# A change to a kernel

A Trainium2 kernel in Tile. Each change is traced through the code before it is run; then its result is given, and at the end why.

## The inputs

From the reference program:

~~~python
D_MODEL = 1024
BATCH = 1
SEQ = 256
DEPTH = 2
DN_HEADS = 4
DN_HEAD_DIM = 128
DN_WIDTH = DN_HEADS * DN_HEAD_DIM
DN_CONV = 4
DN_CHUNK = 64
SWA_HEADS = 8
SWA_HEAD_DIM = 64
SWA_WIDTH = SWA_HEADS * SWA_HEAD_DIM
DILATED_CONFIGS = ((128, 1), (512, 4), (2048, 16))
ATTN_BLOCK = 128
ROPE_THETA = 500000.0
ROPE_DIM = SWA_HEAD_DIM // 4
D_MIX = DN_WIDTH + SWA_WIDTH
IN_SPLITS = (3 * DN_WIDTH, DN_WIDTH, DN_HEADS, DN_HEADS, SWA_WIDTH, SWA_WIDTH, SWA_WIDTH)
IN_WIDTH = sum(IN_SPLITS)
D_FF = 2816
FFN_CONV = 3
NORM_EPS = 1e-6
DEPTH_2 = 1
HEAD_DIM = D_MODEL // 16
GLA_HEADS = 4
GLA_DK = HEAD_DIM // 2
GLA_DV = HEAD_DIM
GLA_GATE_RANK = 16
GLA_GATE_TAU = 16.0
GLA_CHUNK = 64
CONV_CH = 4 * HEAD_DIM
CONV_GROUPS = 4
CONV_WIDTH = 31
DIFF_HEADS = 4
DIFF_D = HEAD_DIM
Q_BLOCK = 128
D_MIX_2 = GLA_HEADS * GLA_DV + CONV_CH + DIFF_HEADS * 2 * DIFF_D
N_IN = sum(IN_SPLITS_2)
N_GROUPS = 4
EXPERTS_PER_GROUP = 4
N_EXPERTS = N_GROUPS * EXPERTS_PER_GROUP
TOP_K = 2
def setup_inputs(seed=0):
    out = dict(first_inputs(seed))
    for name, value in second_inputs(seed + 1).items():
        if name != "x":
            out[name + "_2"] = value
    return out
def setup_inputs(seed=0):
    import zlib
    import numpy as np
    out = dict(_drawn_inputs(seed))
    spreads = {}
    factors = {'post_ffn_norm': 2.752,
     'mix_norm_g_2': 5.645,
     'gla_gate_b_2': 8.0,
     'gla_norm_g_2': 42.7,
     'conv_b_2': 29.059,
     'conv_norm_g_2': 200.0,
     'conv_norm_b_2': 200.0,
     'diff_qnorm_g_2': 8.0,
     'diff_knorm_g_2': 8.0,
     'diff_lq2_2': 8.0,
     'diff_lk2_2': 8.0,
     'diff_subln_g_2': 153.756,
     'ffn_norm_g_2': 16.119,
     'router_group_b_2': 109.532,
     'router_expert_b_2': 135.128}
    for name, (base, spread) in spreads.items():
        noise = np.random.default_rng([zlib.crc32(name.encode()), seed]).standard_normal(out[name].shape)
        drawn = base * np.exp(spread * noise) if base else spread * noise
        out[name] = __import__('jax').numpy.asarray(drawn.astype(out[name].dtype))
    for name, factor in factors.items():
        out[name] = (out[name] * factor).astype(out[name].dtype)
    return out
~~~

## The kernel

This version passes the check below. Parts that the changes do not touch are left out, as marked.

~~~python
import math
from contextlib import ExitStack
import numpy as np
import concourse.bass as bass
import concourse.tile as tile
from concourse import mybir
from concourse._compat import with_exitstack
F32 = mybir.dt.float32
F32R = mybir.dt.float32r
I32 = mybir.dt.int32
AF = mybir.ActivationFunctionType
OP = mybir.AluOpType
AX = mybir.AxisListType
P = 128
S = 256
NT = 2
D = 1024
KT = 8
L1 = 2
FT = 22
START = 3
GENG = (1, 1)
ALT0 = 1
ALT1 = 0
LATE1 = 4
LATE2 = 4
LATEF = 4
ORDERF = (4, 5, 6, 7, 8, 0, 1, 9, 10, 11, 2, 3, *range(12, 22))
DEPTH = 4
EARLY = 0
WR = 5
WH = 5
RING = 7
MORE = (None,) * 5 + ("grow", "hres")
AFTER = 4
KPOOL = ()
GAT = 1
XPOOL = 0
CUT0 = ((0, 512),)
CUT1 = ((512, 768), (768, 1024))
YUP = True
RSQ = (1.0, -0.5, 0.37499722695340487, -0.3125009091063101, 0.27502146815610246, -0.24676164253236588)
PIECES = 4
LAG = True
LAGW = 1
LAGN = 3
EVAC = (0, 1, 2, 3, 4, 5, 6, 7)
LAGB = None
LAGT = 0
LAGK = 7
LAGE = 2
POOLED0 = 0
FIRST = 1
BK0 = (4, 5)
BK1 = (4, 5)
RSW = 1
PS1 = (2, 0, 3, 1)
PSF = (2, 0, 3, 1)
WARM = 8
IDLE_R = 8
IDLE = 6
ORDER2 = "L0D1QG"
OUT2 = (4, 5, 6, 7, 2, 3, 0, 1)
POOLED = 5
POOL1 = 0
POOL2 = 0
POOLF = 0
NEG = -3.0e38
EPS = 1e-6
LAM_INIT = 0.8 - 0.6 * math.exp(-0.3 * 0)
C_ID, C_LE, C_GT = 0, 128, 256
C_DB, C_DC, C_CB = 384, 768, 1152
C_COS, C_SIN = 1536, 1552
C_IDX = 1568
C_IO = C_IDX + 8
C_GM = C_IO + 128
C_N = C_GM + 7 * 128
M_T, M_G = 0, 7 * 64
M_N = 7 * 64 + 7 * 128
A_PM, A_PF, A_DC, A_DO, A_FC, A_FB, A_N = 0, 8, 16, 64, 65, 197, 241
B_MN, B_FN, B_CW, B_CB, B_CG, B_CBB, B_GN, B_DQ, B_DK, B_SL, B_N = 0, 8, 16, 78, 80, 82, 84, 85, 86, 87, 88
def _constants():
    p = np.arange(128)[:, None]
    f = np.arange(128)[None, :]
    c = np.zeros((128, C_N), np.float32)
    c[:, C_ID:C_ID + 128] = p == f
    c[:, C_LE:C_LE + 128] = p <= f
    c[:, C_GT:C_GT + 128] = p > f
    for col, (i, j) in ((0, (p, f)), (128, (p + 128, np.arange(256)[None, :]))):
        n = j.shape[1]
        dist = i - j
        mult = np.where(dist >= 0, (dist <= 128) * 1.0 + (dist % 4 == 0) + (dist % 16 == 0), 0.0)
        c[:, C_DB + col:C_DB + col + n] = np.where(mult > 0, 0.0, NEG)
        c[:, C_DC + col:C_DC + col + n] = mult
        c[:, C_CB + col:C_CB + col + n] = np.where(dist >= 0, 0.0, NEG)
    pos = np.arange(S, dtype=np.float32)
    inv = np.float32(500000.0) ** (-np.arange(0, 16, 2, dtype=np.float32) / np.float32(16))
    ang = (pos[:, None] * inv[None, :]).astype(np.float32)
    for t in range(NT):
        c[:, C_COS + 8 * t:C_COS + 8 * t + 8] = np.cos(ang[t * 128:(t + 1) * 128])
        c[:, C_SIN + 8 * t:C_SIN + 8 * t + 8] = np.sin(ang[t * 128:(t + 1) * 128])
    m = np.zeros((128, M_N), np.float32)
    for lv in range(7):
        s = 1 << lv
        blk, mid = f // (2 * s), (f // (2 * s)) * 2 * s + s
        same = (p // (2 * s)) == blk
        gm = np.where(f >= mid, (p >= mid) & (p <= f), (p > f) & (p < mid)) & same
        c[:, C_GM + 128 * lv:C_GM + 128 * lv + 128] = gm
        cols = np.arange(64)[None, :]
        m[:, M_T + 64 * lv:M_T + 64 * lv + 64] = (p // (2 * s) == cols // s) & (p % (2 * s) >= s)
        m[:, M_G + 128 * lv:M_G + 128 * lv + 128] = same & (p % (2 * s) < s) & (f % (2 * s) >= s)
# ... lines 112 to 117 left out
    def cols(a):
        return a.reshape(-1, 128).T
    def chan(w, c0):
        return w.reshape(KT, 128, -1)[:, :, c0:c0 + 128].transpose(1, 0, 2).reshape(128, 1024)
    def tok(w):
        return w.reshape(4, 2, 128, 512).transpose(0, 2, 1, 3).reshape(4, 128, 1024)
    def narrow(w):
        return w.reshape(KT, 128, -1).transpose(1, 0, 2).reshape(128, -1)
# ... lines 126 to 180 left out
SM_ALOG, SM_DT, SM_RB, SM_LQ, SM_LK, SM_N = 0, 8, 16, 36, 164, 292
class Weave:
    def __init__(self):
        self.now = 0.0
        self.chains = []
    def add(self, gen):
        self.chains.append([gen, 0.0, None])
    def run(self, filler):
        while True:
            moved = False
            for c in self.chains:
                if c[2] is not None and not c[2]():
                    continue
                if c[1] > self.now:
                    continue
                moved = True
                c[2] = None
                try:
                    r = next(c[0])
                except StopIteration:
                    self.chains.remove(c)
                    break
                if callable(r):
                    c[2] = r
                else:
                    self.now += r[0]
                    c[1] = self.now + r[1]
                break
            if moved:
                continue
            if filler is not None:
                try:
                    r = next(filler)
                except StopIteration:
                    filler = None
                    continue
                if r is not None:
                    self.now += r
                    continue
            t = [c[1] for c in self.chains if c[2] is None or c[2]()]
            if not t:
                assert filler is None and not self.chains, "the chains wait for each other"
                return
            self.now = max(self.now, min(t))
@with_exitstack
def emit(ctx, tc, A, out, stop=None, dbg=None):
    nc = tc.nc
    V, SC, G, T = nc.vector, nc.scalar, nc.gpsimd, nc.tensor
    H = 4
    cp = ctx.enter_context(tc.tile_pool(name="cp", bufs=1))
    wp = ctx.enter_context(tc.tile_pool(name="wp", bufs=5))
    psp = ctx.enter_context(tc.tile_pool(name="psp", bufs=1, space=bass.MemoryType.PSUM))
    xp = ctx.enter_context(tc.tile_pool(name="xp", bufs=1))
    cm = ctx.enter_context(tc.tile_pool(name="cm", bufs=3))
# ... lines 235 to 238 left out
    def nm(s):
        cnt[0] += 1
        return f"{s}_{cnt[0]}"
    def bank(i):
        return psp.tile([P, 512], F32, name=nm(f"b{i}"), tag=f"b{i}")
    def tmp(shape, dt=F32, tag="t", bufs=None):
        return pools["cm" if tag in common else "xp" if tag in lasting else "tp"].tile(shape, dt, name=nm(tag), tag=tag, bufs=bufs)
# ... lines 246 to 249 left out
    def phase(n=0):
        share[:] = n, 0
        st = ExitStack()
        pools["tp"] = st.enter_context(tc.tile_pool(name=nm("tp"), bufs=3))
        return st
    def tap(name, ap):
        if dbg and name in dbg:
            nc.sync.dma_start(dbg[name], ap)
    cst = cp.tile([P, C_GM], F32, name="cst")
    nc.scalar.dma_start(cst[:, :C_LE], A["cst"][:, :C_LE])
    gain0 = cp.tile([P, 8], F32, name="gain0")
    nc.scalar.dma_start(gain0, A["par"][0, :, A_PM:A_PM + 8])
    x = cp.tile([P, NT, D], F32, name="x")
    for c in (slice(0, D // 2), slice(D // 2, D)):
        nc.sync.dma_start(x[:, 0, c], A["x"][0, :, c])
    par = cp.tile([P, L1, A_N], F32, name="par")
    msk = cp.tile([P, M_N], mybir.dt.int8, name="msk")
    par2 = cp.tile([P, B_N], F32, name="par2")
    small = cp.tile([P, SM_N], F32, name="small")
    ones = cp.tile([P, 128], F32, name="ones")
    G.memset(ones, 1.0)
    ones1 = ones[:, 0:1]
    SC.activation(tmp([P, 1], tag="ssum"), ones1, AF.Square)
    warm = bank(7)
    for _ in range(WARM):
        T.matmul(warm[:, 0:128], ones, ones, start=True, stop=True)
    ident = cst[:, C_ID:C_ID + 128]
    le = cst[:, C_LE:C_LE + 128]
    gt = cst[:, C_GT:C_GT + 128]
    gtr = cp.tile([P, 128], F32R, name="gtr")
    def late_loads():
        nc.sync.dma_start(cst[:, C_LE:], A["cst"][:, C_LE:C_GM])
        SC.copy(gtr, gt)
        nc.sync.dma_start(par, A["par"].rearrange("l p n -> p l n"))
        nc.sync.dma_start(small, A["small"].to_broadcast([P, SM_N]))
        nc.sync.dma_start(par2, A["par2"])
        for c0, c1 in ((0, 672), (672, M_N)):
            mf = tmp([P, 672], tag="at", bufs=2)
            nc.sync.dma_start(mf[:, :c1 - c0], A["msk"][:, c0:c1])
            G.tensor_copy(msk[:, c0:c1], mf[:, :c1 - c0])
    def tr(o, i):
        return T.transpose(o, i, ident[:i.shape[0], :i.shape[0]]).ins
    def rsqrt(o, v):
        shp = list(v.shape)
        b = tmp(shp, tag="rsq_b")
        a = tmp(shp, tag="rsq_a")
        V.tensor_scalar(o.bitcast(I32), v.bitcast(I32), -0.5, 1597463007.0, op0=OP.mult, op1=OP.add)
        for _ in range(3):
            V.tensor_tensor(a, o, o, op=OP.mult)
            V.scalar_tensor_tensor(b, a, -0.5, v, op0=OP.mult, op1=OP.mult)
            V.scalar_tensor_tensor(o, b, 1.5, o, op0=OP.add, op1=OP.mult)
# ... lines 301 to 313 left out
    def low(l, src, h, eng):
        n = PIECES if eng is G else 1
        w = src.shape[-1] // n
        for i in range(n):
            c = slice(i * w, (i + 1) * w)
            eng.tensor_tensor(l[..., c], src[..., c], h[..., c].bitcast(F32), op=OP.subtract)
    def split(h, l, src, gain=None, eng=V):
        if gain is None:
            SC.copy(h, src)
            low(l, src, h, eng)
        else:
            i = SC.activation(h, src, AF.Identity, scale=gain)
            j = V.scalar_tensor_tensor(l, src, gain, h.bitcast(F32), op0=OP.mult, op1=OP.subtract)
            return i.ins, j.ins
    more = []
    def raw_tile():
        if more:
            more.append(more.pop(0))
            if more[-1]:
                return tmp([P, 1024], tag=more[-1], bufs=1)
        return wp.tile([P, 1024], F32, name=nm("wr"), tag="wr", bufs=WR)
    def weight(ap, eng=None, first=False, raw=None, to=None):
# ... lines 336 to 342 left out
        h, l = to or (wp.tile([P, 1024], F32R, name=nm("wh"), tag="wh", bufs=WH),
                      wp.tile([P, 1024], F32R, name=nm("wl"), tag="wl", bufs=WH))
        if first:
# ... lines 346 to 348 left out
            return h, l
        last = gate.pop() if gate else None
        with tc.issue_after(last) if last else ExitStack():
            heads[:] = [SC.copy(h, raw).ins]
        low(l, raw, h, eng)
        return h, l
    def narrow_w(ap, n):
        raw = tmp([P, KT, n], tag="nr", bufs=1)
        nc.sync.dma_start(raw, ap.rearrange("p (k c) -> p k c", k=KT))
        hl = tmp([P, KT, 2, n], F32R, tag="nh", bufs=1)
        split(hl[:, :, 0], hl[:, :, 1], raw)
        return hl.rearrange("p k j c -> p k (j c)")
    def narrow_gen(p, w, xT):
        xh, xl = xT
        n = w.shape[2]
        for k in range(KT):
            T.matmul(p[:n, :S], w[:, k, :], xh[:, k, :], start=k == 0, stop=False)
            T.matmul(p[:n // 2, :S], w[:, k, :n // 2], xl[:, k, :], start=False, stop=k == KT - 1)
            if k % 4 == 3:
                yield 0.9
    def mm3(o, ah, al, bh, bl, start, stop):
        T.matmul(o, ah, bh, start=start, stop=False)
        T.matmul(o, ah, bl, start=False, stop=False)
        T.matmul(o, al, bh, start=False, stop=stop)
    def xT_tiles(tag="x"):
        return (tmp([P, KT, S], F32R, tag=tag + "h", bufs=1), tmp([P, KT, S], F32R, tag=tag + "l", bufs=1))
    def square_sum(src, n):
        ss = tmp([P, 2], tag="ss")
        for i in range(2):
            junk = tmp([P, 512], tag="half")
            SC.activation(junk, src(i), AF.Square, accum_out=ss[:, i:i + 1])
        return ss
    def rows_in(t, xT, a, g, gain, done):
        xh, xl = xT
        yield lambda: ("out", t) in done and (t == 0 or g is not None or ("w", START) in done)
        after = tc.issue_after(heads[0]) if t and g is None else ExitStack()
        if g is not None:
            residual(t, a, g)
# ... lines 387 to 391 left out
        for k in range(KT):
            last = tr(at[k], x[:, t, k * 128:(k + 1) * 128])
        if g is None and t == 0:
            idle = bank(7)
            for _ in range(IDLE):
                last = turn(last, idle[:, 0:128], ones, ones, start=True, stop=True)
        ins = []
        with after:
            for k in EVAC if g is not None else range(KT):
                ins.append(split(xh[:, k, t * 128:(t + 1) * 128], xl[:, k, t * 128:(t + 1) * 128],
# ... lines 402 to 407 left out
    def row_scales(nv, done, lag):
        rv, hv, R = nv
        for t in range(NT):
            yield lambda: ("x", max(t, RSW)) in done
            with ExitStack() as st:
                for i in ([marks[t if LAGT is None else LAGT][LAGK]] if lag is None else [marks[1][-1]] if lag else []):
                    for j in i[:LAGE]:
                        st.enter_context(tc.issue_after(j))
                r = rsqrt1(square_sum(lambda i: x[:, t, i * 512:(i + 1) * 512], 2), 1.0 / D, rv[:, t:t + 1])
            G.tensor_scalar(hv[:, t:t + 1], r, 0.5, None, op0=OP.mult)
# ... lines 418 to 420 left out
            p = bank(4 + t)
            T.matmul(p[:, 0:128], ones, dg, start=True, stop=True)
            SC.copy(R[:, t * 128:(t + 1) * 128], p[:, 0:128])
            yield (0.2, 3.1)
            done.add(("r", t))
    def boundary(xT, nv, a, row_ap, gain, done, lag=0):
        g = post_norm_rows(row_ap) if row_ap is not None else None
        return [rows_in(t, xT, a, g, gain, done) for t in range(NT)] + [row_scales(nv, done, lag)]
    def norm_values():
        return tmp([P, NT], tag="rv", bufs=2), tmp([P, NT], tag="rv", bufs=2), tmp([P, S], tag="rows", bufs=1)
    def wait(done, key):
        while key not in done:
            yield None
    def post_norm_rows(row_ap):
        g = tmp([P, 2, 512], tag="grow", bufs=1)
        for n in range(2):
            nc.sync.dma_start(g[:, n], row_ap[:, n * 512:(n + 1) * 512].to_broadcast([P, 512]))
        return [g[:, n] for n in range(2)]
    def residual(t, a, g):
        ss = square_sum(lambda n: a[t][n], 2)
        for n in range(2):
            V.tensor_tensor(a[t][n], a[t][n], g[n], op=OP.mult)
        r = rsqrt1(ss, 1.0 / D)
        for n in range(2):
            ns = slice(n * 512, (n + 1) * 512)
            V.scalar_tensor_tensor(x[:, t, ns], a[t][n], r, x[:, t, ns], op0=OP.mult, op1=OP.add)
    def chan_gen(p, w, xT):
        wh, wl = (a.rearrange("p (k c) -> p k c", k=KT) for a in w)
        xh, xl = xT
        n = wh.shape[2]
        for k in range(KT):
            mm3(p[:n, :S], wh[:, k, :], wl[:, k, :], xh[:, k, :], xl[:, k, :], k == 0, k == KT - 1)
            if k % 2:
                yield 0.66
    def tok_gen(a, chunks, xT):
        xh, xl = xT
        for kk in range(4):
            wh, wl = (v.rearrange("p (k c) -> p k c", k=2) for v in weight(chunks[kk]))
            for k2 in range(2):
                k = kk * 2 + k2
                for t in range(NT):
                    sl = slice(t * 128, (t + 1) * 128)
                    mm3(a[t], xh[:, k, sl], xl[:, k, sl], wh[:, k2, :], wl[:, k2, :], k == 0, k == KT - 1)
                    yield 0.65
# ... lines 465 to 467 left out
        def part(j, kk, t):
            if (j, kk) not in ws:
                ws[j, kk] = [v.rearrange("p (k c) -> p k c", k=2) for v in (
                    ahead.pop(0) if ahead else weight(chunks[j][kk], G if len(ws) < (POOLED0 if mid else POOLED) else None, mid and len(ws) < FIRST))]
                if mid:
                    done.add(("w", len(ws)))
            wh, wl = ws[j, kk]
            for k2 in range(2):
                k = kk * 2 + k2
                sl = slice(t * 128, (t + 1) * 128)
                mm3(ps[j][t], xh[:, k, sl], xl[:, k, sl], wh[:, k2, :], wl[:, k2, :], k == 0, k == KT - 1)
# ... lines 479 to 499 left out
    def out_gen(a, chunks, mT, order, ready, held, late_k):
        xh, xl = mT
        def part(k, t, w):
            wh, wl = w
            sl = slice(t * 128, (t + 1) * 128)
            for n in range(2):
                ns = slice(n * 512, (n + 1) * 512)
                mm3(a[t][n], xh[:, k, sl], xl[:, k, sl], wh[:, ns], wl[:, ns], k == order[0], k == order[-1])
        for i, k in enumerate(order):
# ... lines 509 to 516 left out
            else:
                held.append(lambda k=k, w=w: part(k, 1, w))
    def turn(last, o, w, m, **kw):
        with tc.issue_after(last) if last is not None else ExitStack():
            return T.matmul(o, w, m, **kw).ins
    def scores(ps, qks):
        last = None
        for c0, c1, q0 in ((0, 128, 0), (128, 384, 128)):
            for p, (qT, kT) in zip(ps, qks):
                last = turn(last, p[:, c0:c1], qT[:, q0:q0 + 128], kT[:, 0:c1 - c0], start=True, stop=True)
    def probs(p, bias, n):
        sm = tmp([P, 384], tag="sm", bufs=n)
        mx = tmp([P, 2], tag="mx")
        V.tensor_tensor_reduce(sm[:, 0:128], p[:, 0:128], bias[:, 0:128], 1.0, NEG, op0=OP.add, op1=OP.max,
                               accum_out=mx[:, 0:1])
        V.tensor_tensor_reduce(sm[:, 128:384], p[:, 128:384], bias[:, 128:384], 1.0, NEG, op0=OP.add, op1=OP.max,
                               accum_out=mx[:, 1:2])
        nmx = tmp([P, 2], tag="nmx")
        V.tensor_scalar(nmx, mx, -0.125, None, op0=OP.mult)
        return sm, nmx
    QT = ((0, 128), (128, 384))
    def transpose_probs(b, sm):
        p = bank(b)
        for c in range(3):
            tr(p[:, c * 128:(c + 1) * 128], sm[:, c * 128:(c + 1) * 128])
        o = tmp([P, 384], tag="pT", bufs=3)
        SC.copy(o, p[:, :384])
        return o
    def mix_values(os, pTs, vs):
        last = None
        for c, i, p0, start, stop in ((0, 0, 0, True, True), (128, 0, 128, True, False), (128, 1, 256, False, True)):
            for o, pT, v in zip(os, pTs, vs):
                last = turn(last, o[:, c:c + 128], v[i], pT[:, p0:p0 + 128], start=start, stop=stop)
    def silu_half(o, h, tag, n):
        th = tmp([P, n], tag=tag)
        SC.activation(th, h, AF.Tanh)
        V.scalar_tensor_tensor(o, th, 1.0, h, op0=OP.add, op1=OP.mult)
    def silu_tok(a, n, o, hr):
        h = tmp([P, n], tag="half")
        SC.activation(h, a, AF.Identity, scale=hr)
        th = tmp([P, n], tag="half")
        SC.activation(th, h, AF.Tanh)
        V.scalar_tensor_tensor(o, th, 1.0, h, op0=OP.add, op1=OP.mult)
    def head_norm(o, nh, w, c=None, post=None):
        head_norms([o], nh, w, c, post)
# ... lines 562 to 579 left out
    def finish(held, done):
        for f in held:
            f()
            yield 1.3
        if held:
            done.add(("out", 1))
        held.clear()
    def mixer1(l, before, held, a0):
# ... lines 588 to 591 left out
        def second_rows():
            nc.sync.dma_start(x[:, 1, :], A["x"][1])
            done.add(("out", 1))
# ... lines 595 to 609 left out
            def nb():
                fb[0] += 1
                return bank(fb[0] % 3)
            yield from finish(held, done)
            ps = [[bank(PS1[0]), bank(PS1[1])], [bank(PS1[2]), bank(PS1[3])]]
            def end(gi):
                for t in range(NT):
                    SC.activation(toks[gi][t], ps[gi][t], AF.Identity, scale=rv[:, t:t + 1])
                done.add("qk"[gi])
# ... lines 619 to 658 left out
        def conv(p, j, dst):
            q = tmp([P, S], tag="cr", bufs=2)
            V.tensor_tensor(q, p[:, :S], R, op=OP.mult)
            y = tmp([P, S], tag="cy")
            SC.activation(y, q, AF.Identity, scale=half[:, 4 * j + 3:4 * j + 4])
            for d in (1, 2, 3):
                V.scalar_tensor_tensor(y[:, d:], q[:, :S - d], half[:, 4 * j + 3 - d:4 * j + 4 - d], y[:, d:],
                                       op0=OP.mult, op1=OP.add)
            silu_half(dst, y, "cth", S)
# ... lines 668 to 716 left out
        def delta(gi):
            hs = (2 * gi, 2 * gi + 1)
            hsl = slice(2 * gi, 2 * gi + 2)
            A_, B_ = 3 + gi, 5
# ... lines 721 to 735 left out
            TT = tmp([P, NT, 2, 128], tag="TT", bufs=2)
            RR = tmp([P, NT, 2, 128], tag="RR", bufs=2)
# ... lines 738 to 788 left out
            def step_p(lv):
                s = 1 << lv
                pq = bank(A_)
                tv = TTu.rearrange("p u (b j s) -> p u b j s", j=2, s=s)
                for u in range(4):
                    T.matmul(pq[:, u * 64:(u + 1) * 64], atu[:, u, 0, :], tv[:, u, :, 0, :], start=True, stop=True)
                pn = tmp([P, 4, 64], tag="pn")
                SC.activation(pn, pq[:, :256].rearrange("p (h s) -> p h s", h=4), AF.Copy, scale=-1.0)
                return pq, tv, pn
            def step_r():
                rp = bank(B_)
                for u in range(4):
                    tr(rp[:, u * 128:(u + 1) * 128], TTu[:, u, :])
                V.tensor_copy(RRu, rp.rearrange("p (h s) -> p h s", h=4))
# ... lines 803 to 846 left out
            def two(p, c0, pairs):
                for hh in range(2):
                    for n, (x_, y_) in enumerate(pairs):
                        T.matmul(p[:, c0 + hh * 128:c0 + (hh + 1) * 128], x_(hh), y_(hh), start=n == 0,
                                 stop=n == len(pairs) - 1)
                return p[:, c0:c0 + 256].rearrange("p (h s) -> p h s", h=2)
# ... lines 853 to 864 left out
            oc = two(p1, 0, [(lambda h: xc[:, h, 1, :], lambda h: y1[:, h, :])])
            o1 = two(p1, 256, [(lambda h: at[:, 0, h, 1, :], lambda h: y1[:, h, :])])
            V.tensor_tensor(o2a, oc, ee[:, 1, hsl, None].to_broadcast([P, 2, 128]), op=OP.mult)
            SC.copy(od[0][:, hsl, :], o1)
            yield (1.3, 0.1)
            p2 = bank(B_)
# ... lines 871 to 873 left out
            p1 = bank(A_)
            o2 = two(p1, 0, [(lambda h: at[:, 1, h, 1, :], lambda h: y2[:, h, :])])
            V.tensor_tensor(od[1][:, hsl, :], o2, o2a, op=OP.add)
            head_norm(od[1][:, hsl, :], 2, 128, cq[:, 1, :])
            yield (0.43, 4.0)
# ... lines 879 to 972 left out
        def down(i, ah, al, w, ts):
            wh, wl = w
            for t in ts:
                sl = slice(t * 128, (t + 1) * 128)
                for n in range(2):
                    ns = slice(n * 512, (n + 1) * 512)
                    mm3(a[t][n], ah[:, sl], al[:, sl], wh[:, ns], wl[:, ns], i == order[0], i == order[-1])
        def down_any(i, ah, al):
            if i == order[0]:
                a[0][:] = [bank(0), bank(1)]
                a[1][:] = [bank(6), bank(7)]
            w = weight(A["down"][l, i])
            if i < FT - LATEF:
                down(i, ah, al, w, (0, 1))
            else:
                down(i, ah, al, w, (0,))
                late.append(lambda: down(i, ah, al, w, (1,)))
        def conv(j, p, rows=None):
            if rows is not None:
                q = tmp([P, S], tag="fq", bufs=4)
                V.tensor_tensor(q, p, rows, op=OP.mult)
                p = q
            u = tmp([P, S], tag="fu", bufs=4)
            cw = pl[:, A_FC + 3 * j:A_FC + 3 * j + 3]
            SC.activation(u, p, AF.Identity, scale=cw[:, 2:3], bias=pl[:, A_FB + j:A_FB + j + 1])
            for d in (1, 2):
                V.scalar_tensor_tensor(u[:, d:], p[:, :S - d], cw[:, 2 - d:3 - d], u[:, d:], op0=OP.mult, op1=OP.add)
            return u
        def act(i, us):
            SC.activation(us[0], us[0], AF.Gelu_apprx_tanh)
            V.tensor_tensor(us[0], us[0], us[1], op=OP.mult)
            n = order.index(i) % KT
            ah, al = sh[:, n, :], sl_[:, n, :]
            split(ah, al, us[0])
            return ah, al
# ... lines 1008 to 1011 left out
            def end(gi):
                for t in range(NT):
                    rows[gi][t] = tmp([P, 512], tag=f"fr{gi}", bufs=2)
                    SC.activation(rows[gi][t], ps[gi][t], AF.Identity, scale=rv[:, t:t + 1])
# ... lines 1016 to 1044 left out
    def mixer2(before, held, a0):
# ... lines 1046 to 1082 left out
        def nb():
            fb[0] += 1
            return bank(fb[0] % 3)
        def gate_part():
            p = nb()
            yield from narrow_gen(p, glw, xT)
            V.tensor_tensor(lr[:32], p[:32, :S], R[:32], op=OP.mult)
            done.add("lr")
        def gla_part():
            p = bank(0)
            yield from chan_gen(p, weight(w[0]), xT)
            V.scalar_tensor_tensor(gqT, p[:, :S], 32.0 ** -0.5, R, op0=OP.mult, op1=OP.mult)
            p = bank(1)
            yield from chan_gen(p, weight(w[1]), xT)
            V.tensor_tensor(gkT, p[:, :S], R, op=OP.mult)
            done.add("gk")
        def conv_part(ct):
            pa = nb()
            yield from chan_gen(pa, weight(w[2 + 2 * ct]), xT)
            pg = nb()
            yield from chan_gen(pg, weight(w[3 + 2 * ct]), xT)
            th = tmp([P, S], tag="cth")
            V.tensor_tensor(th, pg[:, :S], R, op=OP.mult)
            SC.activation(th, th, AF.Tanh, scale=0.5)
            V.scalar_tensor_tensor(th, th, 1.0, pa[:, :S], op0=OP.add, op1=OP.mult)
            V.tensor_tensor(zp[:, ct, 30:], th, R, op=OP.mult)
            done.add(("zp", ct))
        def diff_part():
            p = [nb(), nb()]
            yield from tok_gen(p, w[18:22], xT)
            for t in range(NT):
                SC.activation(toks[2][t], p[t], AF.Identity, scale=rv[:, t:t + 1])
            done.add("v")
        def value_part():
            p = [bank(0), bank(1)]
            yield from tok_gen(p, w[6:10], xT)
            for t in range(NT):
                SC.activation(gv[t], p[t][:, 0:256], AF.Identity, scale=rv[:, t:t + 1])
                silu_tok(p[t][:, 256:512], 256, gog[t], hv[:, t:t + 1])
            done.add("gv")
# ... lines 1123 to 1127 left out
            def end(gi):
                for t in range(NT):
                    SC.activation(toks[gi][t], ps[gi][t], AF.Identity, scale=rv[:, t:t + 1])
                done.add("qk"[gi])
# ... lines 1132 to 1139 left out
        def conv(ct):
            yield lambda: ("zp", ct) in done
            yield (0, 0.8)
            y = yc[:, ct, :]
            SC.activation(y, zp[:, ct, 0:S], AF.Identity, scale=cwh[:, 31 * ct:31 * ct + 1], bias=par2[:, B_CB + ct:B_CB + ct + 1])
            for j in range(1, 31):
                V.scalar_tensor_tensor(y, zp[:, ct, j:j + S], cwh[:, 31 * ct + j:31 * ct + j + 1], y,
                                       op0=OP.mult, op1=OP.add)
                if j % 3 == 0:
                    yield (0, 2.0)
            done.add(("yc", ct))
# ... lines 1151 to 1179 left out
        def gla():
# ... lines 1181 to 1201 left out
            def level_x(X, half, t):
# ... lines 1203 to 1207 left out
                F = tmp([P, 4, 128], tag="gF", bufs=2)
# ... lines 1209 to 1218 left out
            X = tmp([P, 4, S], tag="gX", bufs=2)
# ... lines 1220 to 1222 left out
            for h0 in (0, 2):
                ps = [bank(3), bank(4)]
                last = None
                for t in range(NT):
                    ts = slice(t * 128, (t + 1) * 128)
                    for h, p in zip((h0, h0 + 1), ps):
                        hp = slice(32 * h, 32 * h + 32)
                        last = turn(last, p[:, ts], gkT[hp, ts], gqT[hp, ts], start=True, stop=True, tile_position=(32 * h, 0))
                for h, p in zip((h0, h0 + 1), ps):
                    V.tensor_tensor(sc[:, h], p[:, :S].rearrange("p (t s) -> p t s", t=NT),
# ... lines 1233 to 1235 left out
            for lp in range(4):
# ... lines 1237 to 1239 left out
                for h0 in (0, 2):
                    ps = [bank(3), bank(4)]
                    hs = [(p, slice(32 * h, 32 * h + 32), (32 * h, 0)) for p, h in zip(ps, (h0, h0 + 1))]
                    last = None
                    for j in range(2):
                        lv = 2 * lp + j
                        Xl = X[:, lv] if lv < 4 else Xn[:, lv - 4]
                        for t in range(1 if lv == 7 else NT):
                            c0 = t * 128
                            ts = slice(c0, c0 + 128)
                            for p, hp, at_ in hs:
                                if lv < 6:
                                    last = turn(last, p[:, j * S + c0:j * S + c0 + 128], Xl[hp, ts], Xl[hp, ts],
                                             start=True, stop=True, tile_position=at_)
                                elif lv == 6:
                                    last = turn(last, p[:64, t * 64:(t + 1) * 64], Xl[hp, c0:c0 + 64], Xl[hp, c0 + 64:c0 + 128],
                                             start=True, stop=True, tile_position=at_)
                                else:
                                    last = turn(last, p[:, S:S + 128], Xl[hp, 0:128], Xl[hp, 128:256], start=True, stop=True,
                                             tile_position=at_)
                    for h, p in zip((h0, h0 + 1), ps):
# ... lines 1261 to 1350 left out
                yield (0, 2.6)
                pTs = [transpose_probs(6 + i, sms[i][0]) for i in range(2)]
                yield (0.66, 1.0)
                yield lambda: "v" in done
                both = bank(2)
                o = [both[:, t * 256:(t + 1) * 256] for t in range(NT)]
                if "od" not in env:
                    env["od"] = [tmp([P, H, 128], tag="tokq", bufs=2) for _ in range(NT)]
                v = toks[2]
                for i, pT in enumerate(pTs):
                    hs = slice((h0 + i) * 128, (h0 + i + 1) * 128)
                    os = slice(i * 128, (i + 1) * 128)
                    T.matmul(o[0][:, os], pT[:, 0:128], v[0][:, hs], start=True, stop=True)
                    T.matmul(o[1][:, os], pT[:, 128:256], v[0][:, hs], start=True, stop=False)
                    T.matmul(o[1][:, os], pT[:, 256:384], v[1][:, hs], start=False, stop=True)
                for t in range(NT):
                    SC.copy(env["od"][t][:, h0:h0 + 2], o[t].rearrange("p (h s) -> p h s", h=2))
                yield (1.3, 0.2)
            done.add("diff")
        def diff_out():
            yield lambda: "diff" in done
            ods = []
            for t in range(NT):
                od = env["od"][t]
                ods.append(od)
            head_norms(ods, 4, 128, post=1.0 - LAM_INIT)
            yield (0, 5.0)
            for t in range(NT):
                p = bank(6 + t)
                for c in range(4):
                    tr(p[:, c * 128:(c + 1) * 128], ods[t][:, c, :])
                split(mh[:, 4:8, t * 128:(t + 1) * 128], ml[:, 4:8, t * 128:(t + 1) * 128],
                      p.rearrange("p (c s) -> p c s", c=4), par2[:, B_SL:B_SL + 1])
            yield (0.9, 0.5)
            for k in range(4, 8):
                done.add(("m", k))
            done.add("diff_end")
        wv = Weave()
        for c in before(xT, nv, a0, done):
            wv.add(c)
        wv.add(diff_prep())
        wv.add(diff())
        wv.add(diff_out())
        wv.add(gla())
        wv.add(conv(0))
        wv.add(conv(1))
        wv.add(conv_out())
        wv.run(fill())
        return late, a
    def onehot(o, v, idx):
        n = v.shape[1]
        m = tmp([P, n], tag="ohm")
        k = tmp([P, n], tag="ohk")
        V.tensor_reduce(m, v, axis=AX.X, op=OP.max)
        for t in range(n):
            V.scalar_tensor_tensor(o[:, t], v[:, t], m[:, t:t + 1], idx, op0=OP.is_equal, op1=OP.mult)
        V.tensor_reduce(k, o, axis=AX.X, op=OP.max)
        for t in range(n):
            V.tensor_scalar(o[:, t], idx, k[:, t:t + 1], None, op0=OP.is_equal)
        return m
    def moe(held, a):
        E, C = 16, 64
        PAIRS = E // 2
        idx = cst[:, C_IDX:C_IDX + 4]
        io1 = cst[:, C_IO:C_IO + C]
        gain = par2[:, B_FN:B_FN + 8]
        rw = tmp([P, KT, 20], tag="rw", bufs=1)
        nc.sync.dma_start(rw.rearrange("p k e -> p (k e)"), A["rw"])
        V.tensor_tensor(rw, rw, gain[:, :, None].to_broadcast([P, KT, 20]), op=OP.mult)
        identr = tmp([P, 128], F32R, tag="identr", bufs=1)
        SC.copy(identr, ident)
        xsh = tmp([P, NT, D], F32R, tag="xh", bufs=1)
        xsl = tmp([P, NT, D], F32R, tag="xl", bufs=1)
        rl = tmp([P, NT, 20], tag="rlog", bufs=1)
        rows = tmp([P, NT], tag="rv", bufs=2)
        goh = tmp([P, NT, 4], tag="goh", bufs=1)
        mem = tmp([P, NT, 4, 4], tag="mem", bufs=1)
        pos = tmp([P, NT, E], tag="pos", bufs=1)
        whl = tmp([P, NT, 2, 5], F32R, tag="whl", bufs=1)
        gs2 = tmp([P, PAIRS, 2, 5], tag="gs2", bufs=1)
        gs = tmp([P, PAIRS, 5], tag="gs", bufs=1)
        share = tmp([P, PAIRS], tag="share", bufs=1)
        sel = tmp([P, NT, E, C], F32R, tag="sel", bufs=1)
        selT = tmp([P, PAIRS, S], F32R, tag="selT", bufs=1)
        xgs = [tmp([P, KT, 4 * C], tag="xg", bufs=2)]
        done = {("out", 0)}
        slots_of = [("hres", 1), ("grow", 1), ("er", RING), ("wr", WR), ("wh", WH), ("wl", WH), ("mh", 2), ("ml", 2)]
        ring = [tag for tag, n in slots_of for _ in range(n)]
        parts = {"mh": [], "ml": []}
        queue, at = [], [0]
        def place():
            tag = ring[at[0] % len(ring)]
            at[0] += 1
            if tag in ("wr", "wh", "wl"):
                return wp.tile([P, D], F32, name=nm("ew"), tag=tag, bufs=WR if tag == "wr" else WH)
            if tag in parts:
                if not parts[tag]:
                    both = tmp([P, 2, D], tag=tag, bufs=1)
                    parts[tag].extend(both[:, j] for j in range(2))
                return parts[tag].pop(0)
            return tmp([P, D], tag=tag, bufs=RING if tag == "er" else 1)
        order = []
        for q in range(PAIRS + 1):
# ... lines 1454 to 1458 left out
        def fetch(n=1):
            for _ in range(min(n, len(todo))):
                queue.append(place())
                nc.sync.dma_start(queue[-1], todo.pop(0))
        def choose(t, es, src):
            return V.tensor_tensor(sel[:, t, es], io1[:, None, :].to_broadcast([P, es.stop - es.start, C]),
                            src[:, es, None].to_broadcast([P, es.stop - es.start, C]), op=OP.is_equal).ins
        def gather(r, ps, ks, t):
            for n, src in enumerate((xsh, xsl)):
                for i, k in enumerate(ks):
                    p = ps[i // 2][:, (i % 2) * 256:(i % 2 + 1) * 256]
                    ins = T.matmul(p, src[:, t, k * 128:(k + 1) * 128], sel[:, t, 4 * r:4 * r + 4, :].rearrange("p e s -> p (e s)"),
                                   start=t == 0 and n == 0 and i % 2 == 0, stop=t == 1 and n == 1 and i % 2 == 1).ins
            return ins
        def gathered(xg, ps, ks):
            for i, k in enumerate(ks):
                src = ps[i // 2][:, (i % 2) * 256:(i % 2 + 1) * 256]
                if i // 2 % 2:
                    V.tensor_scalar(xg[:, k], src, gain[:, k:k + 1], None, op0=OP.mult)
                else:
                    SC.activation(xg[:, k], src, AF.Identity, scale=gain[:, k:k + 1])
        got = []
        chosen = []
        greatest = {}
        def route():
            for t in range(NT):
                yield lambda: ("out", t) in done
                ss = tmp([P, 2], tag="ss")
                for n in range(2):
                    ns = slice(n * 512, (n + 1) * 512)
                    V.tensor_tensor(x[:, t, ns], a[t][n], x[:, t, ns], op=OP.add)
                    junk = tmp([P, 512], tag="half")
                    SC.activation(junk, x[:, t, ns], AF.Square, accum_out=ss[:, n:n + 1])
                yield (0, 1.3)
                xr = tmp([P, KT, 128], tag="xr", bufs=1)
                for kb in range(2):
                    p = bank(2 + 4 * t + kb)
                    for k4 in range(4):
                        k = kb * 4 + k4
                        tr(p[:, k4 * 128:(k4 + 1) * 128], x[:, t, k * 128:(k + 1) * 128])
                    (SC.copy if kb else V.tensor_copy)(xr[:, kb * 4:kb * 4 + 4], p.rearrange("p (k s) -> p k s", k=4))
                r = rsqrt1(ss, 1.0 / D, rows[:, t:t + 1])
                split(xsh[:, t], xsl[:, t], x[:, t, :], eng=G)
                yield (0.9, 0.8)
                p = bank(t)
                for k in range(KT):
                    last = T.matmul(p[:, 0:20], xr[:, k, :], rw[:, k, :], start=k == 0, stop=k == KT - 1).ins
                yield (1.7, 0)
                V.scalar_tensor_tensor(rl[:, t], p[:, 0:20], r, small[:, SM_RB:SM_RB + 20], op0=OP.mult, op1=OP.add)
                greatest["g", t] = onehot(goh[:, t:t + 1], rl[:, t:t + 1, 0:4], idx)
                n = [P, 1, 4]
                o1, o2, e2, el = (tmp(n, tag=tag) for tag in ("o1", "o2", "e2", "el"))
                es = tmp([P, 4, 4], tag="es")
                V.tensor_tensor(es, rl[:, t, 4:20].rearrange("p (g e) -> p g e", g=4),
                                goh[:, t, :, None].to_broadcast([P, 4, 4]), op=OP.mult)
                V.tensor_reduce(el[:, 0], es.rearrange("p g e -> p e g"), axis=AX.X, op=OP.add)
                greatest["e", t] = onehot(o1, el, idx)
                V.scalar_tensor_tensor(e2, o1, NEG, el, op0=OP.mult, op1=OP.add)
                onehot(o2, e2, idx)
                V.tensor_tensor(o1, o1, o2, op=OP.add)
                V.tensor_tensor(mem[:, t], goh[:, t, :, None].to_broadcast([P, 4, 4]), o1.to_broadcast([P, 4, 4]), op=OP.mult)
                greatest["m", t] = el, o1
                done.add(("mem", t))
                yield (0.1, 3.5)
                if t == 1:
                    got.extend(bank(2 + i) for i in range(4))
                    last = gather(0, got, range(KT), 0)
                    idle = bank(7)
                    for _ in range(IDLE_R):
                        last = turn(last, idle[:, 0:128], ones, ones, start=True, stop=True)
                    yield (1.9, 0)
                pp = p[:, 32:48]
                if t:
                    T.matmul(pp, ones, mem[:, 0].rearrange("p g e -> p (g e)"), start=True, stop=False)
                m = mem[:, t].rearrange("p g e -> p (g e)")
                T.matmul(pp, le, m, start=t == 0, stop=True)
                V.tensor_tensor(pos[:, t], pp, m, op=OP.mult)
                chosen[:] = [choose(t, slice(0, 4), pos[:, t])]
                yield (0.3, 0.8)
                if t == 1:
                    done.add("sel")
                if t == 1:
                    gather(0, got, range(KT), 1)
                    yield (1.9, 0.1)
        def shares(t):
            yield lambda: "sel" in done
            share_of(t)
        def share_of(t):
            m, z, den = (tmp([P, 1], tag=tag) for tag in ("smx", "smz", "smd"))
            e4, ep, eo = (tmp([P, 1, 4], tag=tag) for tag in ("e4", "ep", "eo"))
            r = rows[:, t:t + 1]
            el, o = greatest["m", t]
            V.tensor_scalar(m, greatest["g", t], -1.0, None, op0=OP.mult)
            SC.activation(e4[:, 0], rl[:, t, 0:4], AF.Exp, bias=m, accum_out=z)
            m2 = tmp([P, 1], tag="sm2")
            V.tensor_scalar(m2, greatest["e", t], -1.0, None, op0=OP.mult)
            SC.activation(ep[:, 0], el[:, 0], AF.Exp, bias=m2)
            V.reciprocal(z, z)
            V.tensor_tensor(z, z, r, op=OP.mult)
            V.tensor_tensor_reduce(eo[:, 0], o[:, 0], ep[:, 0], 1.0, 0.0, op0=OP.mult, op1=OP.add, accum_out=den)
            V.reciprocal(den, den)
            V.tensor_scalar(eo, eo, den, z, op0=OP.mult, op1=OP.mult)
            split(whl[:, t, 0, 0:4], whl[:, t, 1, 0:4], eo[:, 0])
            split(whl[:, t, 0, 4:5], whl[:, t, 1, 4:5], r)
        todo.extend(order)
        fetch(len(ring))
        wv = Weave()
        wv.add(route())
        for t in range(NT):
            wv.add(shares(t))
        wv.run(finish(held, done))
        gathered(xgs[0], got, range(KT))
        for t in range(NT):
            choose(t, slice(4, E), pos[:, t])
        def slots():
            p = bank(3)
            for q in range(PAIRS):
                for t in range(NT):
                    T.matmul(p[:, q * 10:q * 10 + 10], sel[:, t, 2 * q:2 * q + 2, :].rearrange("p e s -> p (e s)"),
                             whl[:, t].rearrange("p j e -> p (j e)"), start=t == 0, stop=t == NT - 1)
            V.tensor_copy(gs2.rearrange("p q j e -> p (q j e)"), p[:, 0:10 * PAIRS])
            V.tensor_tensor(gs, gs2[:, :, 0], gs2[:, :, 1], op=OP.add)
            g4, s4 = gs.rearrange("p (g q) e -> p g q e", q=2), share.rearrange("p (g q) -> p g q", q=2)
            for h in range(2):
                hp = slice(h * C, (h + 1) * C)
                for q in range(2):
                    V.tensor_copy(s4[hp, :, q], g4[hp, :, q, 2 * q + h])
        def sel_T(qs, b):
            p = bank(b)
            for i, q in enumerate(qs):
                for t in range(NT):
                    c = (i * 2 + t) * 128
                    T.matmul(p[:, c:c + 128], sel[:, t, 2 * q:2 * q + 2, :].rearrange("p e s -> p (e s)"), identr,
                             start=True, stop=True)
            SC.copy(selT[:, qs[0]:qs[-1] + 1, :], p.rearrange("p (q s) -> p q s", q=2))
        halves = (slice(0, C), slice(C, 2 * C))
        def up(q, between=()):
            p = bank(q % 2)
            xg = xgs[q // 2]
            last = None
            for kk in range(4):
                ws = [queue.pop(0).rearrange("p (k c) -> p k c", k=2) for _ in range(2)]
                for k2 in range(2):
                    k = kk * 2 + k2
                    for i, w in enumerate(ws):
                        c = (q % 2 * 2 + i) * C
                        last = turn(last, p[halves[i]], xg[:, k, c:c + C], w[:, k2, :], start=k == 0, stop=k == KT - 1)
                fetch(2)
                for f in between[kk:kk + 1]:
                    if f is not None:
                        f()
            sg = tmp([P, 256], tag="sg", bufs=2)
            SC.activation(sg, p[:, 0:256], AF.Silu, scale=gs[:, q, 4:5])
            hd = tmp([P, 256], tag="hd", bufs=2)
            V.scalar_tensor_tensor(hd, p[:, 256:512], share[:, q:q + 1], sg, op0=OP.mult, op1=OP.mult)
            return hd
        def flip(hd):
            pt = bank(2)
            for j in range(2):
                tr(pt[:, j * 128:(j + 1) * 128], hd[:, j * 128:(j + 1) * 128])
            ah = tmp([P, 2, 128], tag="ah", bufs=2)
            SC.copy(ah, pt[:, 0:256].rearrange("p (j s) -> p j s", j=2))
            return ah
        def down(ah, cuts=(0, 1)):
            ys = [bank(4), bank(5)]
            last = None
            ws = [[queue.pop(0) for _ in range(2)] for _ in range(2)]
            yh, yl = (tmp([P, D], F32R, tag=tag, bufs=2) for tag in ("yh", "yl"))
            steps = [(j, n) for j in range(2) for n in range(2)] if cuts else [(j, n) for n in range(2) for j in range(2)]
            for j, n in steps:
                ns = slice(n * 512, (n + 1) * 512)
                for i in range(2):
                    last = turn(last, ys[n][halves[i]], ah[:, j, halves[i]], ws[j][i][:, ns], start=j == 0, stop=j == 1)
            fetch(4)
            for n in range(2):
                ns = slice(n * 512, (n + 1) * 512)
                split(yh[:, ns], yl[:, ns], ys[n])
            return yh, yl
        def scatter(gys, banks, last=False):
            rows_of = [(q, y) for q, yy in gys for y in yy]
            for i, (n, t) in enumerate((n, t) for n in range(2) for t in range(NT)):
                ns = slice(n * 512, (n + 1) * 512)
                p = bank(banks[i % len(banks)])
                for m, (q, y) in enumerate(rows_of):
                    T.matmul(p, selT[:, q, t * 128:(t + 1) * 128], y[:, ns], start=m == 0, stop=m == len(rows_of) - 1)
                V.tensor_tensor(x[:, t, ns], p, x[:, t, ns], op=OP.add)
                if last:
                    (nc.scalar if t else nc.sync).dma_start(out[t][:, ns], x[:, t, ns])
        def next_rows(r, b, ks):
            def f():
                if len(xgs) == r:
                    xgs.append(tmp([P, KT, 4 * C], tag="xg", bufs=2))
                ps = [bank(i) for i in b]
                for t in range(NT):
                    gather(r, ps, ks, t)
                gathered(xgs[r], ps, ks)
            return f
        def experts():
            state = {}
            def turned(q):
                def f():
                    state["ah"] = flip(state.pop("hd"))
                return f
# ... lines 1662 to 1678 left out
            ys[:] = [(PAIRS - 1, down(state.pop("ah"), ()))]
            scatter(ys, (0, 1, 2, 3), last=True)
        def rest():
            for again in range(1, S // C):
                late = tmp([P, NT, E], tag="late", bufs=2)
                V.tensor_scalar(late, pos, float(-C * again), None, op0=OP.add)
                for t in range(NT):
                    choose(t, slice(0, E), late[:, t])
                todo.extend(order)
                fetch(len(ring))
                del xgs[:]
                for ks in (range(4), range(4, 8)):
                    next_rows(0, (6, 7), ks)()
                experts()
# ... lines 1693 to 1701 left out
        full = nc.values_load(overi[0:1, 0:1], min_val=0, max_val=1,
                              skip_runtime_bounds_check_because="it is a comparison's 0 or 1")
        with tc.If(full > 0):
            rest()
    def store():
        for t in range(NT):
            nc.sync.dma_start(out[t], x[:, t, :])
    def step(row_ap, gain):
        return lambda xT, nv, a, done: boundary(xT, nv, a, row_ap, gain, done, int(LAG) if row_ap is None else LAGB)
    def row(i):
        return A["rows"][:, i * D:(i + 1) * D]
    def stopped(name, held, a, i):
        if stop != name:
            return False
        with phase():
            done = {("out", 0)}
            wv = Weave()
            for c in boundary(xT_tiles(), norm_values(), a, row(i), par[:, 0, 0:8], done, LAGB):
                wv.add(c)
            wv.run(finish(held, done))
        store()
        return True
    with phase(POOL1):
        held, a = mixer1(0, step(None, gain0), [], None)
    for l in range(L1):
        if l:
            with phase(POOL1):
                held, a = mixer1(l, step(row(L1 + l - 1), par[:, l, A_PM:A_PM + 8]), held, a)
        if stopped(f"res{l}", held, a, l):
            return
        with phase(POOLF):
            held, a = ffn(l, step(row(l), par[:, l, A_PF:A_PF + 8]), held, a)
        if stopped(f"layer{l}", held, a, L1 + l):
            return
    with phase(POOL2):
        held, a = mixer2(step(row(2 * L1 - 1), par2[:, B_MN:B_MN + 8]), held, a)
    with phase():
        if stop == "res2":
            for f in held:
# ... lines 1741 to 1747 left out
def kernel(**inputs):
# ... lines 1749 to 1752 left out
    A = {}
    feed = {}
    for name, a in arrays.items():
        feed[f"in_{name}"] = a
        A[name] = nc.dram_tensor(f"in_{name}", a.shape, mybir.dt.from_np(a.dtype), kind="ExternalInput").ap()
    out = nc.dram_tensor("out_0_dram", (NT, 128, D), F32, kind="ExternalOutput").ap()
    with tile.TileContext(nc) as tc:
        emit(tc, A, out)
    r = _run(nc, [feed], core_ids=[0])
    return r.results[0]["out_0_dram"].reshape(1, S, D)
~~~

## The check

Each version is built for the chip and then run in the instruction-level simulator with its race detector on. The run must end, and the outputs must be finite and agree with the reference within bounds. A version can fail by a data race, a semaphore race, a deadlock, NaN or inf, wrong values, a read of memory that it has not written, or a refusal by the build. The simulator fills memory that was never written with NaN and refuses most reads of bytes that still belong to an earlier tile. Tile gives a tile its slot at its first write; tiles of one tag take their slots in the order in which the code first writes them, while other ready work may be reordered; a deadlock over slots is found when the kernel is built.

## Change 1, to the kernel above

~~~diff
--- before.py
+++ after.py
@@ -1507,7 +1507,7 @@
                 V.scalar_tensor_tensor(rl[:, t], p[:, 0:20], r, small[:, SM_RB:SM_RB + 20], op0=OP.mult, op1=OP.add)
                 greatest["g", t] = onehot(goh[:, t:t + 1], rl[:, t:t + 1, 0:4], idx)
                 n = [P, 1, 4]
-                o1, o2, e2, el = (tmp(n, tag=tag) for tag in ("o1", "o2", "e2", "el"))
+                o1, o2, e2, el = (tmp(n, tag=tag, bufs=4) for tag in ("o1", "o2", "e2", "el"))
                 es = tmp([P, 4, 4], tag="es")
                 V.tensor_tensor(es, rl[:, t, 4:20].rearrange("p (g e) -> p g e", g=4),
                                 goh[:, t, :, None].to_broadcast([P, 4, 4]), op=OP.mult)
@@ -1542,7 +1542,8 @@
                     yield (1.9, 0.1)
         def shares(t):
             yield lambda: "sel" in done
-            share_of(t)
+            with tc.issue_after(chosen[-1]):
+                share_of(t)
         def share_of(t):
             m, z, den = (tmp([P, 1], tag=tag) for tag in ("smx", "smz", "smd"))
             e4, ep, eo = (tmp([P, 1, 4], tag=tag) for tag in ("e4", "ep", "eo"))
~~~

### Trace

1. The diff, hunk by hunk.
 - Hunk 1, in `route`: tags `o1`, `o2`, `e2`, `el` (shape [128, 1, 4], F32) get `bufs=4`. No index changes.
 - Hunk 2, in `shares`: `share_of(t)` now runs inside `tc.issue_after(chosen[-1])`. It touches the Vector instructions of `share_of(0)` and `share_of(1)`. No PSUM bank or tile is added.

2. Space for hunk 1. If the pool default is 3, four tags gain one slot each. With 16 bytes of payload per slot and padding to 32 bytes, that is about 128 bytes per partition. The growth is small, so no sum is formed.

3. Is `chosen[-1]` defined, and which instruction is it? `chosen[:] = [choose(t, slice(0, 4), pos[:, t])]` keeps a one-element list, and `choose` returns `.ins` of a `V.tensor_tensor`. Each `shares` chain first yields `lambda: "sel" in done`, and `done.add("sel")` runs only at `t == 1`, after that assignment. For both chains `chosen[-1]` is therefore the Vector `choose` of t=1, already traced.

4. Which instructions get the edge? `issue_after` adds a NoSync edge from each instruction traced on the same engine, here Vector. In `share_of(0)` these include `V.tensor_scalar(m, greatest["g", 0], ...)`, `V.tensor_scalar(m2, greatest["e", 0], ...)` and the `V.tensor_tensor_reduce` that reads `o`. The Scalar `Exp` calls get no edge of their own, but they wait for `m` and `m2` as data. None of the Vector reads can now be moved ahead of `choose(1)`.

5. What does `choose(1)` need? It reads `pos[:, 1]`, written from `pp` and `mem[:, 1]`. `mem[:, 1]` needs `goh[:, 1]` and `o1` of t=1. `goh` comes from `onehot(goh[:, t:t+1], ...)` and `o1` from `onehot(o1, el, idx)`. Each such call writes its `m` first and uses `m[:, t:t + 1]` in the comparison.

6. Do the tiles held for `share_of(0)` block those writes? For `el` and `o1` there are two allocations each, t=0 and t=1, against four slots. Both fit, so hunk 1 closes this question for its own tags.

7. `share_of` also holds other tiles. `greatest["g", t]` and `greatest["e", t]` are the value returned by `onehot`, which is `m = tmp([P, n], tag="ohm")`, with no `bufs`. The membership lists `common` and `lasting` are left out, but `tmp` can pick only `cm` (bufs=3), `xp` (bufs=1) or `tp`. The printed `phase` opens `tp` with bufs=3. So `ohm` has at most three slots.

8. The `ohm` allocations by hand, with three slots:
 - t=0: g0 is slot 0, e0 is slot 1, and the call `onehot(o2, e2, idx)` takes slot 2 (s0). s0 is dropped when that call ends, while g0 and e0 are still to be read by `share_of(0)`.
 - t=1: g1 can take slot 2 at best, from s0. It is itself held for `share_of(1)`.
 - e1 then needs a slot, and g0, e0 and g1 hold all three.

9. Who releases one? A tile's release depends on all its accessors. The last reader of g0 and of e0 is a `V.tensor_scalar` in `share_of(0)`, and that of g1 is in `share_of(1)`. By step 4 all three are queued behind `choose(1)`. By step 5 `choose(1)` needs `o1` of t=1, which needs e1 written. The cycle is e1 slot → read of g0, e0 or g1 → `choose(1)` → `pos[:, 1]` → `mem[:, 1]` → `o1` → e1. If slots rotate strictly instead, g1 already waits for g0, and the same cycle closes one call earlier.

10. Why is the version before the change free of it? The read of g0 needs only g0 and a `smx` slot, and that of e0 only e0 and a `sm2` slot, so the scheduler may place both before the t=1 writes although the code traces them later. The new edge removes exactly that freedom.

11. Remaining places. `smx`, `smz`, `smd`, `e4`, `ep`, `eo` and `sm2` are each allocated twice in this stretch, and `whl` is a single tile with distinct t slices. Operand types are unchanged, and a NoSync edge between instructions of one engine adds no semaphore to race on. PSUM use is the same.

12. Weighing. The operand and space checks show nothing. The slot cycle on `ohm` does not depend on timing: with three slots or fewer there is no order in which e1 gets its slot. The forecast is a deadlock over slots, found when the kernel is built.

Verdict before the run: it deadlocks (chance of passing: 4 in 100).

### Result

The version deadlocked.

~~~text
DeadlockException: Deadlock detected!
Tile hres_2016_10296 (needed by I-10297, InstDMACopy from kernel.py::1462) is waiting for a slot of tag 'hres' of pool 'cm' (bufs=1); all of that tag's slots are held by hres_1929_9955.
Tile grow_2017_10298 (needed by I-10299, InstDMACopy from kernel.py::1462) is waiting for a slot of tag 'grow' of pool 'cm' (bufs=1); all of that tag's slots are held by grow_1930_9957.
Tile ew_2038_10427 (needed by I-10428, InstDMACopy from kernel.py::1462) is waiting for a slot of tag 'wr' of pool 'wp' (bufs=5); all of that tag's slots are held by ew_1938_9973, ew_1939_9975, ew_1940_9977, ew_1941_9979, ew_1942_9981.
Tile ohm_1989_10169 (needed by I-10171, InstTensorReduce from kernel.py::1404) is waiting for a slot of tag 'ohm' of pool 'tp_1912' (bufs=3); all of that tag's slots are held by ohm_1963_10067, ohm_1970_10080, ohm_1982_10156.
Tile b6_2028_10370 (needed by I-10372, InstMatmult from kernel.py::1470) is waiting for a slot of tag 'b6' of pool 'psp' (bufs=1); all of that tag's slots are held by b6_2024_10340.
Tile b7_2029_10371 (needed by I-10374, InstMatmult from kernel.py::1470) is waiting for a slot of tag 'b7' of pool 'psp' (bufs=1); all of that tag's slots are held by b7_2025_10341.
Tile b2_2032_10396 (needed by I-10397, InstMatmult from kernel.py::1592) is waiting for a slot of tag 'b2' of pool 'psp' (bufs=1); all of that tag's slots are held by b2_1993_10184.
Tile er_2018_10304 (needed by I-10305, InstDMACopy from kernel.py::1462) is waiting for a slot of tag 'er' of pool 'tp_1912' (bufs=7); all of that tag's slots are held by er_1931_9959, er_1932_9961, er_1933_9963, er_1934_9965, er_1935_9967, er_1936_9969, er_1937_9971.
Tile ew_2045_10454 (needed by I-10455, InstDMACopy from kernel.py::1462) is waiting for a slot of tag 'wh' of pool 'wp' (bufs=5); all of that tag's slots are held by ew_1943_9983, ew_1944_9985, ew_1945_9987, ew_1946_9989, ew_1947_9991.
[cut]
~~~

## Trying a fix

Steps 8 and 9 found it. `ohm_1989` is e1; `ohm_1963`, `ohm_1970` and `ohm_1982` are g0, e0 and g1, holding all three slots of `tp_1912`. Four maxima stay held while s1 needs a fifth slot; six also covers rotation. The message is cut.

~~~diff
--- before.py
+++ after.py
@@ -1400,5 +1400,5 @@
     def onehot(o, v, idx):
         n = v.shape[1]
-        m = tmp([P, n], tag="ohm")
+        m = tmp([P, n], tag="ohm", bufs=6)
         k = tmp([P, n], tag="ohk")
         V.tensor_reduce(m, v, axis=AX.X, op=OP.max)
~~~

`route` calls `onehot` three times per t, so `ohm` has six allocations and now six slots. None waits for `share_of`, whichever slot order is used, and `o1` of t=1 and then `choose(1)` can run. `ohk` is read only inside its call, and `o1` and `el` have two allocations each. The new risk is space: three more padded slots of a 4-byte payload in a phase with large tiles, which seems small. Chance of passing: 90 in 100.

The patched version passed the check.

The run confirms that six `ohm` slots remove the cycle and that the larger reservation fits; the patched version was not run on a chip. The patch cures the fault and keeps both hunks of the change, giving up only the space of three small slots. The run does not show that five slots would do, nor that `bufs=4` on `o1`, `o2`, `e2` and `el` is needed. The printed code shows no second tag to mend.

## Why change 1 failed

The rule is in the statement of the check: a tile gets its slot at its first write, so a slot must be free then. A slot is freed only after all accessors of its tile, including a reader that an ordering edge has delayed.

Before the change, no edge tied the reads of the t=0 maxima to the t=1 `choose`, so the scheduler could place them first and free their slots.

On a chip. The build stops while the instructions are being ordered, so no program exists and nothing reaches a chip.

The trace in hindsight. Steps 7 to 9 decided it, and they hold. Step 7 leaned on the left-out membership lists but bounded each case; the message settles the pool and its `bufs=3`. Of step 9's two slot orders, strict rotation did not occur, since the group maximum of t=1 holds a slot. Step 10 fits the code, though the earlier version's actual schedule is not printed. The trace named no second fault, and the patched version, which raised only the slots of `ohm`, showed none.

To carry over. When an ordering edge delays the last readers of tiles, count for every tag of the tiles that those readers keep held, including tiles returned by helpers, how many must be live at once before the edge's source can run, and compare that with the tag's slots.
